# Hybrid layer: gated linear recurrence plus top-k sparse attention, then layer norm

A Trainium2 kernel in raw Bass, and a series of changes to it. Each change is traced through the code, then its result is given.

The kernel takes 512 tokens of width 1024 through 31 main weight units on PE, with float32 operands split into a high and a low part, and ScalarE or VectorE empties the two projection banks. Time is cut into quarters: each unit has four, and each engine issues its share of quarter `q` in program order. Branch B is top-k attention with 32 head-by-block items. Branch A is a gated recurrence over two pairs of heads, whose start quarters are the two entries of `Q_TREE`; each pair sends 12 tree items through two `log_bank` slots. Named semaphores order the engines, with waits written as running counts such as `5 * p + 5`.

## The inputs

The reference program's inputs, by name, type and shape:

~~~text
x: float32 [1, 512, 1024]
w_in: float32 [1, 1024, 6728]
b_in: float32 [1, 6728]
w_up_a: float32 [1, 512, 1024]
w_up_b: float32 [1, 512, 1024]
w_out: float32 [1, 1024, 1024]
lb_logits: float32 [1, 512]
norm_a_g: float32 [1, 512]
rel_bias: float32 [32, 8]
ln_g: float32 [1, 1024]
ln_b: float32 [1, 1024]
~~~

## The kernel

This version passes the check below. Parts that the changes do not touch are left out, as marked.

~~~python
from contextlib import ExitStack
import numpy as np
import concourse.bass as bass
from concourse import mybir
F32 = mybir.dt.float32
F32R = mybir.dt.float32r
I32 = mybir.dt.int32
ALU = mybir.AluOpType
ACT = mybir.ActivationFunctionType
P = 128
D_MODEL, SEQ, DEPTH = 1024, 512, 1
D_A = D_B = 512
HEADS_A, HEADS_B, HEADS_I = 4, 8, 8
TOPK = min(256, SEQ // 4)
BUCKETS, MAX_DISTANCE = 32, 128
ALPHA = (2 * DEPTH) ** 0.25
LN_EPS, RMS_EPS = 1e-5, 1e-6
KT = D_MODEL // P
TB = SEQ // P
UW = 256
QSCALE = 64 ** -0.5
WSCALE = HEADS_I ** -0.5
NEG = -1e30
TAKEN = -3e38
F_FLOOR = -40.0
SEG = 64
NSEG = SEQ // SEG
LEVELS = (64, 32, 16, 8, 4, 2, 1)
UNITS = ["kiwi", "qi0", "qi1", "zb0", "zb1", "za0", "za1", "qb0", "kb0", "vb0", "qb1", "kb1", "vb1",
         "ia0", "ia1", "fa0", "qa0", "fa1", "qa1", "ga0", "ga1", "ga2", "ga3",
         "gb0", "gb1", "up0", "gb2", "up1", "gb3", "up2", "up3"]
NMAIN = len(UNITS)
NOUT = 4
NU = NMAIN + NOUT
COLUMNS = {"qa": 0, "fa": 512, "ia": 1024, "za": 1536, "qb": 2048, "kb": 2560, "vb": 3072, "zb": 3584,
           "qi": 4096, "ki": 4608, "wi": 4672, "ga": 4680, "gb": 5704}
WKI = 64 + HEADS_I
NPROJ = [sum(not n.startswith("up") for n in UNITS[:u]) for u in range(NMAIN + 1)]
DOTS = [(b, h) for b in range(1, TB) for h in range(HEADS_I)]
ITEMS = [(b, 4 * g + h) for g in range(2) for b in range(TB) for h in range(4)]
GROUPS = [(g, b) for g in range(2) for b in range(TB)]
QK0 = len(DOTS)
TREE0 = QK0 + len(ITEMS)
N_CONSTS = 6
T5W = SEQ + P
TREE = [("diag", 0), ("diag", 1), ("lv", 0), ("128", 0), ("256", 0), ("256", 1),
        ("lv", 1), ("lv", 2), ("lv", 3), ("lv", 4), ("lv", 5), ("lv", 6)]
NTREE = len(TREE)
Q_DOTS = 4 * 3
Q_ITEM = [39 + i if i < 16 else 55 + 2 * (i - 16) // 3 for i in range(len(ITEMS))]
Q_GROUP = [Q_ITEM[4 * n + 3] + 3 for n in range(len(GROUPS))]
Q_TREE = (73, 83)
Q_MERGE = 4 * UNITS.index("gb0")
TURNS = sorted([(q + 1, 0, i) for i, q in enumerate(Q_ITEM)] + [(q, 1, n) for n, q in enumerate(Q_GROUP)])
TURNS = [t[1:] for t in TURNS]
ROUNDS = TOPK // 8
def topk_rounds():
    plan = {}
    for b, first, per in ((1, 17, 2), (2, 25, 2), (3, 33, 1.5)):
        for r in range(ROUNDS):
            plan.setdefault(first + int(r / per), []).append((b, r))
    return plan
def lvl_item(pair, lv):
    return TREE0 + NTREE * pair + TREE.index(("lv", lv))
def hybrid_kernel(nc, x_t, x_tok, w_units, w_kiwi, b_cols, b_ia, b_vb, lb_cols, g_cols, rel_bias,
                  ln_g, ln_b, one_hot, ident, causal, tree_masks, out):
    with ExitStack() as ctx:
        def sb(name, shape, dt=F32, stack=ctx):
            return stack.enter_context(nc.sbuf_tensor(name, shape, dt))
        def sem(name):
            return ctx.enter_context(nc.semaphore(name))
# ... lines 72 to 77 left out
        masks_sb = sb("masks_sb", [P, len(LEVELS), 64], I32)
        bias = sb("bias", [P, 2 * NMAIN])
        bias_q = sb("bias_q", [P, 2 * NMAIN])
        bias_ia, bias_vb = sb("bias_ia", [P, D_A]), sb("bias_vb", [P, D_B])
        w_idx = sb("w_idx", [P, TB, HEADS_I])
        lb = sb("lb", [P, 7, HEADS_A])
        g_a = sb("g_a", [P, HEADS_A])
        eps = sb("eps", [P, 2])
# ... lines 86 to 138 left out
        ps = [ctx.enter_context(nc.psum_tensor(f"bank{i}", [P, 512], F32)) for i in range(8)]
# ... lines 140 to 142 left out
        t5_rep = nc.dram_tensor("t5_rep", [P, HEADS_B, T5W], F32).ap()
# ... lines 144 to 176 left out
        def unit_width(u):
            return WKI if u < NMAIN and UNITS[u] == "kiwi" else UW
        def raw(u):
            w = unit_width(u)
            return w_raw[:, u % 2, 0:KT * w].rearrange("p (k n) -> p k n", k=KT)
        def split_target(u, over_x, ring):
            if NMAIN <= u < NMAIN + 2:
                c = (u - NMAIN) * UW
                return over_x[:, :, c:c + UW]
            return ring[:, u % 2, :, 0:unit_width(u)]
        def wait_split_target(eng, u):
            gb3, up2, up3 = (UNITS.index(n) for n in ("gb3", "up2", "up3"))
            last = {NMAIN: gb3, NMAIN + 1: gb3, NMAIN + 2: up2, NMAIN + 3: up3}.get(u, u - 2)
            if last >= 0:
                eng.wait_ge(part_done, 2 * last + (2 if last else 1))
        def wait_proj_out(eng, name, i):
            eng.wait_ge(proj_out[i], NPROJ[UNITS.index(name)] + 1)
        def wait_log_out(eng, idx):
            eng.wait_ge(log_out[idx % 2], idx // 2 + 1)
        def wait_turn_out(eng, idx):
            eng.wait_ge(turn_out[idx % 2], idx // 2 + 1)
        def item_turn(i):
            return TURNS.index((0, i))
        def group_turn(n):
            return TURNS.index((1, n))
        def wait_tree_out(eng, p):
            wait_log_out(eng, TREE0 + NTREE * (p + 1) - 2)
            wait_log_out(eng, TREE0 + NTREE * (p + 1) - 1)
        def wait_lvl_multiplied(eng, p, lv):
            eng.wait_ge(log_full, TREE0 + NTREE * p + TREE.index(("lv", lv)) + 1)
        def items_at(q):
            return [i for i in range(len(ITEMS)) if Q_ITEM[i] == q]
        def groups_at(q):
            return [n for n in range(len(GROUPS)) if Q_GROUP[n] == q]
        def rows(h):
            return slice(64 * (h % 2), 64 * (h % 2) + 64)
        def queries(b):
            return slice(b * P, b * P + P)
        def tree_at(q):
            return [(p, n) for p in range(2) for n in range(NTREE) if Q_TREE[p] + n // 2 == q]
        def flat(ap):
            return ap.rearrange("p a t -> p (a t)")
        def groups(tile, h):
            return tile.rearrange("p (n w) -> p n w", w=2 * h)
        def strided(base, dims):
            return bass.AP(base.tensor, base.offset, [list(base.ap[0])] + dims)
        def att_blocks(a, h=None):
            step = SEQ + P
            if h is None:
                return strided(att[:, a, 0, 0:P], [[step, TB], [1, P]])
            return strided(att[:, a, 0, h:P], [[step, TB], [2 * h, 64 // h], [1, h]])
        def z_part(n):
            return (z_b if n < 4 else z_a)[:, n % 4, :]
        def wait_dist(eng, p, lv):
            if lv % 2:
                eng.wait_ge(dist_dve, 3 * p + lv // 2 + 1)
            else:
                eng.wait_ge(dist_pool, 4 * p + lv // 2 + 1)
        def part_out_at(q):
            u, i = (q // 4 - 1, 1) if q % 4 == 0 else (q // 4, 0)
            if u < 0 or q % 2 or not UNITS[u][2:].isdigit():
                return None
            return UNITS[u][:2], 2 * int(UNITS[u][2]) + i
        def merged_at(q):
            part = part_out_at(q)
            return part[1] if part and part[0] == "up" else None
        def level_distance(engine, p, lv):
            h = LEVELS[lv]
            c = groups(flat(cum[:, 2 * p:2 * p + 2, :]), h)
            return engine.tensor_tensor(groups(dec[:, lv % 2, :], h), c,
                                        c[:, :, h - 1:h].broadcast_to([P, 2 * SEQ // (2 * h), 2 * h]), ALU.subtract)
# ... lines 248 to 281 left out
        def _(pe):
            def split_product(dst, a_hi, a_lo, b_hi, b_lo, first, last):
                nc.tensor.matmul(dst, a_hi, b_hi, start=first, stop=False)
                nc.tensor.matmul(dst, a_hi, b_lo, start=False, stop=False)
                return nc.tensor.matmul(dst, a_lo, b_hi, start=False, stop=last)
            def wait_piece(u, k):
                if k % 2 == 0:
                    pe.wait_ge(lo_done, 4 * u + k // 2 + 1)
                if u == 0:
                    pe.wait_ge(x_lo_done, k + 1)
            def wait_bank(u, i):
                if NPROJ[u]:
                    pe.wait_ge(proj_out[i], NPROJ[u])
# ... lines 295 to 316 left out
            def turn_wi():
                wait_proj_out(pe, "kiwi", 0)
                pe.wait_ge(early_in, 32)
                for t in range(TB):
                    mm = nc.tensor.transpose(proj_bank[1][:, t * HEADS_I:(t + 1) * HEADS_I], k_idx[64:WKI, queries(t)],
                                             id_sb[64:WKI, 64:WKI])
                mm.then_inc(part_done, 1)
# ... lines 324 to 341 left out
            def log_slot(idx):
                if idx >= 2:
                    wait_log_out(pe, idx - 2)
                return log_bank[idx % 2]
# ... lines 346 to 388 left out
            def turn_group(n):
                m = group_turn(n)
                pe.wait_ge(out_out[n % 2], n // 2 + 1)
                wait_turn_out(pe, m - 2)
                for c in range(2):
                    mm = nc.tensor.transpose(turn_bank[m % 2][:, queries(c)], o_tok[:, n % 2, queries(c)], id_sb[:])
                mm.then_inc(turn_full, 1)
            def tree(p, n):
# ... lines 397 to 399 left out
                if kind == "diag":
                    pe.wait_ge(k_done, 2 * (p + 1))
                    for t in range(TB):
                        mm = nc.tensor.matmul(dst[:, queries(t)], k_a[:, m, queries(t)],
# ... lines 404 to 442 left out
            def mean_square(h):
                i = len(TURNS) + h
                pe.wait_ge(sq_done, h + 1)
                wait_turn_out(pe, i - 2)
                nc.tensor.matmul(turn_bank[i % 2][:], ones_sb[:], square[:, h % 2, :], start=True,
                                 stop=True).then_inc(turn_full, 1)
# ... lines 449 to 469 left out
            def t5_table():
                pe.wait_ge(table_in, 32)
                for c in range(2):
                    mm = nc.tensor.matmul(turn_bank[c][0:HEADS_B, 0:T5W // 2], rel_sb[:],
                                          hot_sb[:, c * T5W // 2:(c + 1) * T5W // 2], start=True, stop=True)
                mm.then_inc(table_full, 1)
# ... lines 476 to 509 left out
        def _(act):
            def round_tiles(u, k):
                nc.scalar.activation(split_target(u, x_hi, w_hi)[:, k, :], raw(u)[:, k, :],
                                     ACT.Copy).then_inc(hi_done, 1)
            def split_hi(u, a):
                if u == 0:
                    act.wait_ge(w_in[0][0], 16)
                else:
                    act.wait_ge(w_in[u % 2][a], 16 * (u // 2 + (a == 0 or u % 2)))
                if a == 0:
                    wait_split_target(act, u)
                round_tiles(u, slice(4 * a, 4 * a + 4))
            def leave_bank(u, i):
                name = UNITS[u]
                kind = name[:2]
                if kind in ("vb", "ia", "up") or (name == "kiwi" and i == 1):
                    return
                act.wait_ge(part_done, 2 * u + i + 1)
                tile = 0 if name == "kiwi" else 2 * int(name[2]) + i
                c = 2 * u + i
                func, b_col, scale = ACT.Identity, bias[:, c:c + 1], 1.0
                if kind == "ki":
                    nc.scalar.activation(k_idx[0:WKI, :], proj_bank[0][0:WKI, :], ACT.Identity,
                                         bias=bias[0:WKI, c:c + 1]).then_inc(proj_out[0], 1)
                    nc.scalar.preload_act_table_set("sigmoid_and_others")
                    return
                elif kind == "qi":
                    dst = q_idx[:, tile, :]
                elif kind == "qb":
                    dst, b_col, scale = q_b[:, tile, :], bias_q[:, c:c + 1], QSCALE
                    act.wait_ge(bias_q_done, 1)
                elif kind == "kb":
                    dst = k_b[:, tile, :]
                elif kind in ("zb", "za"):
                    n = 2 * (u - UNITS.index("zb0")) + i
                    if n == 0:
                        act.wait_ge(x_lo_done, KT)
                    nc.scalar.activation(gate_a[:, n, :], proj_bank[i][:], ACT.Sigmoid, bias=b_col).then_inc(z_sig, 1)
                    return
                elif kind in ("fa", "qa"):
                    dst = (cum if kind == "fa" else q_a)[:, tile, :]
                    if name == "fa0" and i == 0:
                        act.wait_ge(pen_done, TB - 1)
                elif kind == "ga":
                    dst = gate_a[:, tile, :]
                    if tile == 0:
                        wait_proj_out(act, "za1", 0)
                        wait_proj_out(act, "za1", 1)
                else:
                    dst, func = g_b[:, tile % 4, :], ACT.Sigmoid
                    if tile == 0:
                        act.wait_ge(branch_a, HEADS_A)
                    elif tile >= 4:
                        act.wait_ge(mix_done, tile - 3)
                nc.scalar.activation(dst, proj_bank[i][:], func, bias=b_col, scale=scale).then_inc(proj_out[i], 1)
            def relu(i):
                b, h = DOTS[i]
                act.wait_ge(log_full, i + 1)
                if i >= 2:
                    act.wait_ge(relu_used, i - 1)
                n = (b + 1) * P
                nc.scalar.activation(relus[:, i % 2, 0:n], log_bank[i % 2][:, 0:n], ACT.Relu,
                                     scale=QSCALE).then_inc(log_out[i % 2], 1)
            def softmax_exp(i):
# ... lines 574 to 579 left out
                n = (b + 1) * P
                nc.scalar.activation(prob[:, i % 2, 0:n], logit[:, i % 2, 0:n], ACT.Exp,
                                     bias=nmax[:, i % 2:i % 2 + 1], scale=-1.0,
                                     accum_out=prob_sum[:, i // 4 % 2, h % 4:h % 4 + 1]).then_inc(exp_done, 1)
            def forget(p, n):
                act.wait_ge(f_dve, 4 * p + (1, 1, 2, 2, 4)[n])
                if n in (1, 3):
                    act.wait_ge(f_act, 5 * p + (1, 0, 3)[n - 1])
                if n == 0:
                    if p == 0:
                        act.wait_ge(lb_step, 4)
                        nc.scalar.activation(lb[:, 6, :], lb[:, 5, :], ACT.Ln, bias=1.0, scale=-1.0).then_inc(lb_log, 1)
                    nc.scalar.activation(dec[:, 0, :], dec[:, 0, :], ACT.Exp).then_inc(f_act, 1)
                elif n == 1:
                    nc.scalar.activation(dec[:, 0, :], dec[:, 0, :], ACT.Ln, bias=1.0).then_inc(f_act, 1)
                elif n == 2:
                    nc.scalar.activation(dec[:, 1, :], dec[:, 1, :], ACT.Exp, scale=-1.0).then_inc(f_act, 1)
                elif n == 3:
                    act.wait_ge(lb_log, 1)
                    for a in range(2):
                        c = slice(a * SEQ, a * SEQ + SEQ)
                        nc.scalar.activation(dec[:, 1, c], dec[:, 1, c], ACT.Ln, bias=1.0,
                                             scale=lb[:, 5, 2 * p + a:2 * p + a + 1]).then_inc(f_act, 1)
                else:
                    if p:
                        act.wait_ge(log_full, TREE0 + NTREE)
                        act.wait_ge(qk_done, 12)
                    for a in range(2):
                        nc.scalar.activation(k_a[:, a, :], k_c[:, 1, a * SEQ:a * SEQ + SEQ], ACT.Exp,
                                             bias=lb[:, 6, 2 * p + a:2 * p + a + 1]).then_inc(k_done, 1)
            def near_factors(p):
                act.wait_ge(cum_done, 2 * (p + 1))
                cp = cum[:, 2 * p:2 * p + 2, :]
                if p:
                    act.wait_ge(far_f_done, p)
                    wait_lvl_multiplied(act, 0, 0)
                    act.wait_ge(far_done, 6)
                nc.scalar.activation(far_g[:], cp[:, :, SEG - 1::SEG], ACT.Exp).then_inc(seg_decay, 1)
                nc.scalar.activation(q_r[:], cp, ACT.Exp).then_inc(rl_done, 1)
                wait_dist(act, p, 0)
                nc.scalar.activation(flat(k_l[:]), dec[:, 0, :], ACT.Exp).then_inc(rl_done, 1)
            def level_factors(p, lv):
                wait_dist(act, p, lv)
                h = LEVELS[lv]
                v = groups(dec[:, lv % 2, :], h)
                nc.scalar.activation(v[:, :, h:2 * h], v[:, :, h:2 * h], ACT.Exp).then_inc(fac_done, 1)
                nc.scalar.activation(v[:, :, 0:h], v[:, :, 0:h], ACT.Exp, scale=-1.0).then_inc(fac_done, 1)
            def tree_copy(p, n):
                kind, m = TREE[n]
# ... lines 629 to 644 left out
            def squares(h):
                act.wait_ge(recur_done, h + 1)
                if h >= 2:
                    act.wait_ge(branch_a, h - 1)
                nc.scalar.activation(square[:, h % 2, :], out_bank[h % 2][:], ACT.Square).then_inc(sq_done, 1)
            def inverse_rms(h):
                i = len(TURNS) + h
                act.wait_ge(turn_full, i + 1)
                nc.scalar.activation(square[:, h % 2, :], turn_bank[i % 2][:], ACT.Ln,
                                     bias=eps[:, 0:1]).then_inc(turn_out[i % 2], 1)
                wait_turn_out(act, i)
                nc.scalar.activation(square[:, h % 2, :], square[:, h % 2, :], ACT.Exp,
                                     scale=-0.5).then_inc(rms_done, 1)
            def round_merged(m):
                act.wait_ge(mix_done, m + 1)
                nc.scalar.activation(m_hi[:, m, :], mix[:, m % 2, :], ACT.Copy).then_inc(m_hi_done, 1)
            def side(q):
                for i in range(2 * (q - Q_DOTS), 2 * (q - Q_DOTS) + 2):
                    if 0 <= i < len(DOTS):
                        relu(i)
                for i in items_at(q):
                    softmax_exp(i)
                for p, n in tree_at(q + 1):
                    if TREE[n][0] == "lv" and TREE[n][1]:
                        level_factors(p, TREE[n][1])
                for p in range(2):
                    at = q - Q_TREE[p]
                    if at == -5:
                        forget(p, 0)
                        forget(p, 1)
                    if at == -4:
                        forget(p, 2)
                        forget(p, 3)
                    if at == -3:
                        forget(p, 4)
                        near_factors(p)
                for p, n in tree_at(q):
                    tree_copy(p, n)
                for h in range(HEADS_A):
                    if q == Q_TREE[h // 2] + 7:
                        squares(h)
                    if q == Q_TREE[h // 2] + 8:
                        inverse_rms(h)
            act.dma_start(w_raw[:, 0, 0:KT * WKI], w_kiwi).then_inc(w_in[0][0], 16)
            act.dma_start(bias[:], b_cols).then_inc(early_in, 16)
            act.dma_start(id_sb[:], ident).then_inc(early_in, 16)
            split_hi(0, 0)
            split_hi(0, 1)
            act.dma_start(rel_sb[:], rel_bias).then_inc(table_in, 16)
            act.dma_start(hot_sb[:], one_hot).then_inc(table_in, 16)
            for dst, src in ((lb[:, 0, :], lb_cols), (g_a[:], g_cols), (causal_sb[:], causal), (masks_sb[:], tree_masks),
                             (bias_ia[:], b_ia.partition_broadcast(P)), (bias_vb[:], b_vb.partition_broadcast(P))):
                act.dma_start(dst, src).then_inc(consts_in, 16)
# ... lines 698 to 701 left out
            for q in range(4 * NMAIN):
# ... lines 703 to 711 left out
                if q == Q_ITEM[0] - 2:
                    nc.scalar.preload_act_table_set("natural_log_exp_and_others")
                    act.wait_ge(lb_step, 1)
                    nc.scalar.activation(lb[:, 2, :], lb[:, 1, :], ACT.Exp).then_inc(lb_exp, 1)
                if q == Q_MERGE:
                    nc.scalar.preload_act_table_set("sigmoid_and_others")
# ... lines 718 to 736 left out
            for t in range(TB):
                act.wait_ge(y_aggr, t + 1)
                nc.scalar.activation(rstd[:, t, 0:1], aggr[:, t, 1:2], ACT.Ln, bias=eps[:, 1:2]).then_inc(ln_log, 1)
                act.wait_ge(ln_log, t + 1)
                nc.scalar.activation(rstd[:, t, 1:2], rstd[:, t, 0:1], ACT.Exp, scale=-0.5).then_inc(ln_rstd, 1)
        @block.vector
        def _(dve):
            steps = [0]
            def link(ins):
                steps[0] += 1
                ins.then_inc(dve_step, 1)
                dve.wait_ge(dve_step, steps[0])
            def split_x(k):
                dve.wait_ge(x_in[k], 16)
                nc.vector.tensor_copy(x_hi[:, k, :], x_raw[:, k, :]).then_inc(x_hi_done, 1)
                dve.wait_ge(x_hi_done, k + 1)
                nc.vector.tensor_tensor(x_lo[:, k, :], x_raw[:, k, :], x_hi[:, k, :].bitcast(F32),
                                        ALU.subtract).then_inc(x_lo_done, 1)
            def lower_bound():
                nc.vector.tensor_tensor(lb[:, 1, :], lb[:, 0, :], lb[:, 0, :], ALU.subtract).then_inc(lb_step, 1)
                dve.wait_ge(lb_exp, 1)
                nc.vector.reciprocal(lb[:, 3, :], lb[:, 2, :]).then_inc(lb_step, 1)
                dve.wait_ge(lb_step, 2)
                nc.vector.tensor_tensor(lb[:, 4, :], lb[:, 2, :], lb[:, 3, :], ALU.mult).then_inc(lb_step, 1)
                dve.wait_ge(lb_step, 3)
                nc.vector.tensor_tensor(lb[:, 5, :], lb[:, 4, :], lb[:, 4, :], ALU.subtract).then_inc(lb_step, 1)
                dve.wait_ge(lb_step, 4)
            def leave_bank(u, i):
                name = UNITS[u]
                kind = name[:2]
                if kind in ("vb", "ia"):
                    n = int(name[2])
                    c = slice(n * UW, n * UW + UW)
                    if kind == "ia":
                        dve.wait_ge(rep_out, 16)
                    dve.wait_ge(part_done, 2 * u + i + 1)
                    row = (bias_vb if kind == "vb" else bias_ia)[:, c].unsqueeze(1).broadcast_to([P, 2, UW])
                    nc.vector.tensor_tensor((v_b if kind == "vb" else v_a)[:, 2 * i:2 * i + 2, c],
                                            proj_bank[i][:].rearrange("p (t n) -> p t n", t=2), row,
                                            ALU.add).then_inc(proj_out[i], 1)
                elif kind in ("zb", "za"):
                    n = 2 * (u - UNITS.index("zb0")) + i
                    dve.wait_ge(z_sig, n + 1)
                    nc.vector.scalar_tensor_tensor(out=z_part(n), in0=proj_bank[i][:],
                                                   scalar=bias[:, 2 * u + i:2 * u + i + 1], in1=gate_a[:, n, :],
                                                   op0=ALU.add, op1=ALU.mult).then_inc(proj_out[i], 1)
                elif name == "kiwi" and i == 1:
                    dve.wait_ge(part_done, 2 * u + 2)
                    nc.vector.tensor_scalar(
                        w_idx[:], proj_bank[1][:, 0:TB * HEADS_I].rearrange("p (t h) -> p t h", t=TB),
                        WSCALE, None, ALU.mult).then_inc(proj_out[1], 1)
                    nc.vector.tensor_copy(k_idx[64:P, :], k_idx[0:64, :]).then_inc(k_twice, 1)
            def add_score(i):
# ... lines 790 to 807 left out
            def topk_round(b, r):
                link(nc.vector.max(best8[:], score[b][:]))
                link(nc.vector.match_replace(score[b][:], best8[:], score[b][:], TAKEN))
                if r == ROUNDS - 1:
                    nc.vector.tensor_scalar(pen[b][:], score[b][:], TAKEN, NEG, ALU.not_equal,
                                            ALU.mult).then_inc(pen_done, 1)
            def move_probs(i):
                b, h = ITEMS[i]
# ... lines 816 to 832 left out
            def divide_group(n):
# ... lines 834 to 840 left out
                nc.vector.tensor_tensor(o_tok[:, n % 2, :].rearrange("p (h d) -> p h d", h=4),
                                        out_bank[n % 2][:, 0:256].rearrange("p (h d) -> p h d", h=4),
                                        prob_rcp[:, n % 2, :].unsqueeze(2).broadcast_to([P, 4, 64]),
                                        ALU.mult).then_inc(out_out[n % 2], 1)
            def gate_group(n):
                g, b = GROUPS[n]
# ... lines 847 to 853 left out
                nc.vector.tensor_tensor(z, turn_bank[m % 2][:, 0:256].rearrange("p (c t) -> p c t", c=2), z,
                                        ALU.mult).then_inc(turn_out[m % 2], 1)
            def forget(p, n):
                f = flat(cum[:, 2 * p:2 * p + 2, :])
                if n == 0:
                    if p == 0:
                        dve.wait_ge(pv_done, len(ITEMS))
                    else:
                        dve.wait_ge(qk_done, 12)
                    for name in (f"fa{p}", f"qa{p}"):
                        wait_proj_out(dve, name, 0)
                        wait_proj_out(dve, name, 1)
                    nc.vector.scalar_tensor_tensor(out=dec[:, 0, :], in0=f, scalar=-1.0, in1=f, op0=ALU.mult,
                                                   op1=ALU.min).then_inc(f_dve, 1)
                    nc.vector.tensor_scalar(dec[:, 1, :], f, F_FLOOR, None, ALU.max).then_inc(f_dve, 1)
                else:
                    if p:
                        dve.wait_ge(log_full, TREE0 + NTREE)
                    log_sig = k_c[:, 0, :]
                    dve.wait_ge(f_act, 5 * p + 2)
                    nc.vector.scalar_tensor_tensor(out=log_sig, in0=f, scalar=0.0, in1=dec[:, 0, :], op0=ALU.min,
                                                   op1=ALU.subtract).then_inc(f_dve, 1)
                    dve.wait_ge(f_dve, 4 * p + 3)
                    nc.vector.tensor_tensor(k_c[:, 1, :], log_sig, f, ALU.subtract).then_inc(f_dve, 1)
                    dve.wait_ge(f_dve, 4 * p + 4)
                    dve.wait_ge(f_act, 5 * p + 5)
                    link(nc.vector.tensor_tensor(log_sig, log_sig, dec[:, 1, :], ALU.add))
                    dve.wait_ge(reset_set, 2)
                    for a in range(2):
                        nc.vector.tensor_tensor_scan(cum[:, 2 * p + a, :], reset[:], log_sig[:, a * SEQ:a * SEQ + SEQ],
                                                     0.0, ALU.mult, ALU.add).then_inc(cum_done, 1)
            def near_products(p):
                dve.wait_ge(rl_done, 2 * p + 2)
                dve.wait_ge(k_done, 2 * (p + 1))
                nc.vector.tensor_tensor(q_r[:], q_r[:], q_a[:, 2 * p:2 * p + 2, :], ALU.mult).then_inc(near_done, 1)
                nc.vector.tensor_tensor(k_l[:], k_l[:], k_a[:], ALU.mult).then_inc(near_done, 1)
            def far_products(p):
                dve.wait_ge(near_done, 2 * p + 2)
                dve.wait_ge(far_f_done, p + 1)
                if p:
                    dve.wait_ge(log_full, TREE0 + NTREE)
                for kind, (src, quad0) in enumerate(((k_l, 0), (q_r, 2))):
                    for a in range(2):
                        s4 = src[:, a, :].rearrange("p (b s t) -> p b s t", b=2, t=SEG)[:, :, quad0:quad0 + 2, :]
                        f4 = far_f[:, kind, a, :].rearrange("p (b s) -> p b s", b=2)
                        nc.vector.tensor_tensor(far[:, kind, a, :].rearrange("p (b s t) -> p b s t", b=2, t=SEG), s4,
                                                f4.unsqueeze(3).broadcast_to([P, 2, 2, SEG]),
                                                ALU.mult).then_inc(far_done, 1)
                for kind, (src, half) in enumerate(((k_l, 0), (q_r, 256)), 2):
                    s4 = src[:, :, half:half + 256].rearrange("p a (s t) -> p a s t", t=SEG)
                    nc.vector.tensor_tensor(far[:, kind, :, :].rearrange("p a (s t) -> p a s t", t=SEG), s4,
                                            far_f[:, kind, :, :].unsqueeze(3).broadcast_to([P, 2, 4, SEG]),
                                            ALU.mult).then_inc(far_done, 1)
            def distance(p, lv):
                if lv > 1:
                    dve.wait_ge(qk_done, 2 * (6 * p + lv - 2))
                level_distance(nc.vector, p, lv).then_inc(dist_dve, 1)
            def level_products(p, lv):
# ... lines 912 to 919 left out
                nc.vector.tensor_tensor(flat(q_c[:, ring]).rearrange("p (n t) -> p n t", t=h), v[:, :, h:2 * h],
                                        q[:, :, h:2 * h], ALU.mult).then_inc(qk_done, 1)
                nc.vector.tensor_tensor(groups(k_c[:, ring, :], h)[:, :, 0:h], v[:, :, 0:h], k[:, :, 0:h],
                                        ALU.mult).then_inc(qk_done, 1)
            def tree_place(p, n):
                kind, m = TREE[n]
# ... lines 926 to 930 left out
                if kind == "diag":
                    if p:
                        dve.wait_ge(recur_done, m + 1)
                    nc.vector.tensor_tensor(att_blocks(m), bank[:].rearrange("p (t n) -> p t n", t=TB),
                                            id_sb[:].unsqueeze(1).broadcast_to([P, TB, P]),
                                            ALU.mult).then_inc(log_out[idx % 2], 1)
                    return
                h = LEVELS[m]
# ... lines 939 to 948 left out
            def link_level(p, lv):
                wait_log_out(dve, TREE0 + NTREE * p + TREE.index(("lv", lv - 1)))
            def gate_branch_a(h):
# ... lines 952 to 955 left out
                root = square[:, h % 2, :]
                nc.vector.tensor_tensor(root, out_bank[h % 2][:], root, ALU.mult).then_inc(out_out[h % 2], 1)
                dve.wait_ge(out_out[h % 2], len(GROUPS) // 2 + h // 2 + 1)
                nc.vector.scalar_tensor_tensor(out=z_a[:, h, :], in0=root, scalar=g_a[:, h:h + 1], in1=z_a[:, h, :],
                                               op0=ALU.mult, op1=ALU.mult).then_inc(branch_a, 1)
            def split_branches(j):
                z = z_a if j < 2 else z_b
                dve.wait_ge(branch_a, HEADS_A)
                dve.wait_ge(o_hi_done, j + 1)
                nc.vector.tensor_tensor(flat(o_lo[:, 2 * j:2 * j + 2, :]), flat(z[:, 2 * j % 4:2 * j % 4 + 2, :]),
                                        flat(o_hi[:, 2 * j:2 * j + 2, :]).bitcast(F32),
                                        ALU.subtract).then_inc(o_lo_done, 1)
            def merge(m):
# ... lines 969 to 976 left out
                mx, gb = mix[:, m % 2, :], g_b[:, m % 4, :]
                nc.vector.tensor_tensor(mx, up_bank[fa][:], gate_a[:, m, :], ALU.mult).then_inc(up_out[fa], 1)
                nc.vector.tensor_tensor(gb, up_bank[fb][:], gb, ALU.mult).then_inc(up_out[fb], 1)
                dve.wait_ge(up_out[fa], m // 2 + 1)
                dve.wait_ge(up_out[fb], m // 2 + 1)
                nc.vector.tensor_tensor(mx, mx, gb, ALU.add).then_inc(mix_done, 1)
                dve.wait_ge(m_hi_done, m + 1)
                nc.vector.tensor_tensor(m_lo[:, m, :], mx, m_hi[:, m, :].bitcast(F32),
                                        ALU.subtract).then_inc(m_lo_done, 1)
            def residual(t, half):
                c = slice(half * 512, half * 512 + 512)
                dve.wait_ge(y_full, TB * half + t + 1)
                dve.wait_ge(res_in[t], 16)
                link(nc.vector.scalar_tensor_tensor(out=y_sb[:, t, c], in0=x_res[:, t, c], scalar=ALPHA,
                                                    in1=y_bank[half][t][:], op0=ALU.mult, op1=ALU.add))
                link(nc.vector.bn_stats(stats[:, t, half, :], y_sb[:, t, c]))
            def side(q):
                u, j = q // 4, q % 4
                if j == 0 and u >= 1:
                    leave_bank(u - 1, 1)
                if j == 2:
                    leave_bank(u, 0)
                for i in range(2 * (q - Q_DOTS), 2 * (q - Q_DOTS) + 2):
                    if 0 <= i < len(DOTS):
                        add_score(i)
                for n in groups_at(q):
                    divide_group(n)
                for i in items_at(q - 1):
                    move_probs(i)
                for n in groups_at(q):
                    gate_group(n)
                for i in items_at(q):
                    logits(i)
                for b, r in rounds.get(q, ()):
                    topk_round(b, r)
                for p in range(2):
                    at = q - Q_TREE[p]
                    if at == -5:
                        forget(p, 0)
                    if at == -4:
                        forget(p, 1)
                    if at == -2:
                        near_products(p)
                    if at == -1:
                        far_products(p)
                    if at == 0:
                        distance(p, 1)
                    if at == 2:
                        level_products(p, 1)
                        distance(p, 3)
                        level_products(p, 2)
                    if at == 3:
                        level_products(p, 3)
                        distance(p, 5)
                        level_products(p, 4)
                    if at == 4:
                        level_products(p, 5)
                        level_products(p, 6)
                for p, n in tree_at(q):
                    tree_place(p, n)
                for h in range(HEADS_A):
                    if q == Q_TREE[h // 2] + 8:
                        gate_branch_a(h)
                if Q_MERGE <= q < Q_MERGE + 4:
                    split_branches(j)
                m = merged_at(q)
                if m is not None:
                    merge(m)
            for k in range(KT):
                split_x(k)
            dve.wait_ge(early_in, 32)
            nc.vector.tensor_scalar(bias_q[:], bias[:], QSCALE, None, ALU.mult).then_inc(bias_q_done, 1)
            for q in range(4 * NMAIN):
                side(q)
# ... lines 1051 to 1060 left out
            for t in range(TB):
# ... lines 1062 to 1066 left out
                for c in (slice(0, 512), slice(512, 1024)):
                    y = y_sb[:, t, c]
                    link(nc.vector.scalar_tensor_tensor(out=y, in0=y, scalar=aggr[:, t, 0:1], in1=ln_gb[:, 0, c],
                                                        op0=ALU.subtract, op1=ALU.mult))
                    nc.vector.scalar_tensor_tensor(out=y, in0=y, scalar=rstd[:, t, 1:2], in1=ln_gb[:, 1, c],
                                                   op0=ALU.mult, op1=ALU.add).then_inc(y_done, 1)
        @block.gpsimd
        def _(pool):
            nc.gpsimd.memset(ones_sb[:], 1.0 / P)
            nc.gpsimd.memset(eps[:, 0:1], RMS_EPS)
            nc.gpsimd.memset(eps[:, 1:2], LN_EPS).then_inc(pool_set, 1)
            def split_lo(u, j):
                pool.wait_ge(hi_done, 2 * u + j // 2 + 1)
                k = slice(2 * j, 2 * j + 2)
                nc.gpsimd.tensor_tensor(split_target(u, x_lo, w_lo)[:, k, :], raw(u)[:, k, :],
                                        split_target(u, x_hi, w_hi)[:, k, :].bitcast(F32),
                                        ALU.subtract).then_inc(lo_done, 1)
            def bias_and_penalty(i):
                b, h = ITEMS[i]
                if i == 0:
                    pool.wait_ge(t5_in, 16)
                    pool.wait_ge(consts_in, 16 * N_CONSTS)
                if h == 0 and b:
                    pool.wait_ge(pen_done, b)
                if i >= 2:
                    pool.wait_ge(exp_done, i - 1)
                n = (b + 1) * P
                nc.gpsimd.tensor_tensor(logit[:, i % 2, 0:n], t5[:, h, SEQ - n:SEQ], pen[b][:] if b else causal_sb[:],
                                        ALU.add).then_inc(logit_pre, 1)
            def make_reset():
                pool.wait_ge(pv_done, len(ITEMS))
                nc.gpsimd.memset(far_f[:], 1.0)
                nc.gpsimd.memset(reset[:], 1.0).then_inc(reset_set, 1)
                pool.wait_ge(reset_set, 1)
                nc.gpsimd.memset(reset[:, 0:SEQ:SEG], 0.0).then_inc(reset_set, 1)
            def end_distance(p):
                pool.wait_ge(cum_done, 2 * (p + 1))
                c = flat(cum[:, 2 * p:2 * p + 2, :]).rearrange("p (s t) -> p s t", t=SEG)
                nc.gpsimd.tensor_tensor(dec[:, 0, :].rearrange("p (s t) -> p s t", t=SEG),
                                        c[:, :, SEG - 1:SEG].broadcast_to([P, 2 * NSEG, SEG]), c,
                                        ALU.subtract).then_inc(dist_pool, 1)
            def far_factors(p):
                pool.wait_ge(seg_decay, p + 1)
                if p:
                    pool.wait_ge(far_done, 6)
                n = 7 * p
                g = far_g
                for dst, src in ((far_f[:, 0, :, 0:4:2], g[:, :, 1:8:4]), (far_f[:, 1, :, 1:4:2], g[:, :, 2:8:4]),
                                 (far_f[:, 2, :, 2:3], g[:, :, 3:4]), (far_f[:, 3, :, 1:2], g[:, :, 4:5])):
                    n += 1
                    nc.gpsimd.tensor_copy(dst, src).then_inc(far_f_step, 1)
                for dst, x, y in ((far_f[:, 2, :, 1:2], far_f[:, 2, :, 2:3], g[:, :, 2:3]),
                                  (far_f[:, 3, :, 2:3], far_f[:, 3, :, 1:2], g[:, :, 5:6]),
                                  (far_f[:, 2, :, 0:1], far_f[:, 2, :, 1:2], g[:, :, 1:2])):
                    pool.wait_ge(far_f_step, n)
                    n += 1
                    nc.gpsimd.tensor_tensor(dst, x, y, ALU.mult).then_inc(far_f_step, 1)
                pool.wait_ge(far_f_step, n)
                nc.gpsimd.tensor_tensor(far_f[:, 3, :, 3:4], far_f[:, 3, :, 2:3], g[:, :, 6:7],
                                        ALU.mult).then_inc(far_f_done, 1)
            def distance(p, lv):
                if lv == 2:
                    pool.wait_ge(rl_done, 2 * p + 2)
                else:
                    pool.wait_ge(qk_done, 2 * (6 * p + lv - 2))
                level_distance(nc.gpsimd, p, lv).then_inc(dist_pool, 1)
            def side(q):
                j = q % 4
# ... lines 1135 to 1174 left out
def tree_level_masks():
    key, n = np.arange(P)[:, None], np.arange(64)[None, :]
    return np.stack([(key // (2 * h) == n // h) & (key % (2 * h) < h) for h in LEVELS], 1).astype(np.int32)
def kernel(**inputs):
# ... lines 1179 to 1182 left out
    def unit(rows_by_tile):
        return rows_by_tile.reshape(KT, P, -1).transpose(1, 0, 2).reshape(P, -1)
# ... lines 1185 to 1212 left out
    args = [nc.dram_tensor(f"in_{k}", v.shape, mybir.dt.from_np(v.dtype), kind="ExternalInput").ap()
            for k, v in arrays.items()]
    out = nc.dram_tensor("out_0", (TB, P, D_MODEL), F32, kind="ExternalOutput").ap()
# ... lines 1216 to 1219 left out
~~~

## The check

Each version is built for the chip and then run in the instruction-level simulator with its race detector on. The run must end, and the outputs must be finite and agree with the reference within bounds. A version can fail by a data race (a PSUM bank conflict among them), a semaphore race, a deadlock, NaN or inf, wrong values, a read of memory that it has not written, or a refusal by the build. The simulator fills memory that was never written with NaN and refuses most reads of bytes that still belong to an earlier tile.

## Change 1, to the kernel above

~~~diff
--- before.py
+++ after.py
@@ -49,7 +49,7 @@
 Q_DOTS = 4 * 3
 Q_ITEM = [39 + i if i < 16 else 55 + 2 * (i - 16) // 3 for i in range(len(ITEMS))]
 Q_GROUP = [Q_ITEM[4 * n + 3] + 3 for n in range(len(GROUPS))]
-Q_TREE = (73, 83)
+Q_TREE = (73, 81)
 Q_MERGE = 4 * UNITS.index("gb0")
 TURNS = sorted([(q + 1, 0, i) for i, q in enumerate(Q_ITEM)] + [(q, 1, n) for n, q in enumerate(Q_GROUP)])
 TURNS = [t[1:] for t in TURNS]
~~~

The change moves the second entry of `Q_TREE` from 83 to 81, so pair 1 starts eight quarters after pair 0. Two things are to be checked: whether VectorE issues `level_products(0, 6)` before `forget(1, 0)` waits for `qk_done` 12, and whether `log_full` can reach `TREE0 + NTREE` before `forget(1, 1)` holds back VectorE's remaining `tree_place` calls of pair 0.

VectorE's `side(q)` loops `for p in range(2)`, so pair 0 goes first within a quarter. With 73 for pair 0, `level_products(0, 1)` and `(0, 2)` fall in quarter 75, levels 3 and 4 in quarter 76, levels 5 and 6 in quarter 77. Each call adds 2 to `qk_done`. With 81 for pair 1, `at == -5` puts `forget(1, 0)` in quarter 76, behind levels 3 and 4. It starts with `dve.wait_ge(qk_done, 12)`, and the four calls issued so far give 4 × 2 = 8.

The missing 4 counts belong to levels 5 and 6, which VectorE itself issues one quarter later. The Trainium skill's PSUM page calls the VectorE queue strict FIFO, so they cannot pass the wait that needs them.

`forget(1, 1)`, with its `log_full` count of 56 + 12 = 68, stands in quarter 77 ahead of `tree_place(0, 8)` and `tree_place(0, 9)`. VectorE never gets there. It stops at 8 of 12, ScalarE's `forget(1, 0)` never sees `f_dve` 5, and the kernel deadlocks.

Verdict: it deadlocks.

Result: the version deadlocked.

~~~text
DeadlockException: Deadlock detected!
simulate(): machine quiescent with 9 timeline(s) still parked — deadlock:
  Core 0: DVE waits for an instruction of its own.
  Core 0: DVE is stuck at I-4296 (EventSemaphore, just before kernel.py:866): qk_done (Sem176) is 8 and must be >= 12. DVE I-4310 (TensorTensor, kernel.py:920) would add 1, but comes 11 instructions after this wait, on the same engine; 15 more instructions would add to it.
  Core 0: PL is stuck at I-4899 (TensorTensor, kernel.py:1081): hi_done (Sem134) is 41 and must be >= 42. ACT I-3344 (Activation, kernel.py:512) would add 1, but comes 3 instructions after I-3339, where ACT is stuck; 28 more instructions would add to it.
[cut]
~~~

## Change 2, to the kernel above

This one passes the check and is taken as given; a later change starts from it.

~~~diff
--- before.py
+++ after.py
@@ -49,7 +49,7 @@
 Q_DOTS = 4 * 3
 Q_ITEM = [39 + i if i < 16 else 55 + 2 * (i - 16) // 3 for i in range(len(ITEMS))]
 Q_GROUP = [Q_ITEM[4 * n + 3] + 3 for n in range(len(GROUPS))]
-Q_TREE = (73, 83)
+Q_TREE = (75, 84)
 Q_MERGE = 4 * UNITS.index("gb0")
 TURNS = sorted([(q + 1, 0, i) for i, q in enumerate(Q_ITEM)] + [(q, 1, n) for n, q in enumerate(Q_GROUP)])
 TURNS = [t[1:] for t in TURNS]
@@ -761,6 +761,7 @@
                 dve.wait_ge(lb_step, 3)
                 nc.vector.tensor_tensor(lb[:, 5, :], lb[:, 4, :], lb[:, 4, :], ALU.subtract).then_inc(lb_step, 1)
                 dve.wait_ge(lb_step, 4)
+                nc.vector.tensor_scalar(lb[:, 6, :], lb[:, 5, :], -1.0, 1.0, ALU.mult, ALU.add).then_inc(lb_step, 1)
             def leave_bank(u, i):
                 name = UNITS[u]
                 kind = name[:2]
@@ -870,7 +871,7 @@
                     if p:
                         dve.wait_ge(log_full, TREE0 + NTREE)
                     log_sig = k_c[:, 0, :]
-                    dve.wait_ge(f_act, 5 * p + 2)
+                    dve.wait_ge(f_act, 6 * p + 2)
                     nc.vector.scalar_tensor_tensor(out=log_sig, in0=f, scalar=0.0, in1=dec[:, 0, :], op0=ALU.min,
                                                    op1=ALU.subtract).then_inc(f_dve, 1)
                     dve.wait_ge(f_dve, 4 * p + 3)
~~~

## Change 3, to the kernel above

This one passes the check and is taken as given; a later change starts from it.

~~~diff
--- before.py
+++ after.py
@@ -49,7 +49,7 @@
 Q_DOTS = 4 * 3
 Q_ITEM = [39 + i if i < 16 else 55 + 2 * (i - 16) // 3 for i in range(len(ITEMS))]
 Q_GROUP = [Q_ITEM[4 * n + 3] + 3 for n in range(len(GROUPS))]
-Q_TREE = (73, 83)
+Q_TREE = (74, 83)
 Q_MERGE = 4 * UNITS.index("gb0")
 TURNS = sorted([(q + 1, 0, i) for i, q in enumerate(Q_ITEM)] + [(q, 1, n) for n, q in enumerate(Q_GROUP)])
 TURNS = [t[1:] for t in TURNS]
~~~

## Change 4, on top of change 2

~~~diff
--- before.py
+++ after.py
@@ -49,7 +49,7 @@
 Q_DOTS = 4 * 3
 Q_ITEM = [39 + i if i < 16 else 55 + 2 * (i - 16) // 3 for i in range(len(ITEMS))]
 Q_GROUP = [Q_ITEM[4 * n + 3] + 3 for n in range(len(GROUPS))]
-Q_TREE = (75, 84)
+Q_TREE = (74, 83)
 Q_MERGE = 4 * UNITS.index("gb0")
 TURNS = sorted([(q + 1, 0, i) for i, q in enumerate(Q_ITEM)] + [(q, 1, n) for n, q in enumerate(Q_GROUP)])
 TURNS = [t[1:] for t in TURNS]
~~~

The change moves `Q_TREE` from (75, 84) to (74, 83), so both pairs run one quarter earlier. Two things are to be checked: whether the `f_act` wait for `6 * p + 2` in VectorE's `forget(1, 1)` is met by ScalarE work that needs nothing VectorE issues later, and whether `pv_done` and the `proj_out` counts for `fa0` and `qa0` can arrive before `forget(0, 0)` blocks VectorE.

ScalarE's `forget` raises `f_act` five times per pair, so pair 1 starts from 5. Stages 0 and 1, quarter 78, make it 7, and stage 2, quarter 79, makes it 8 = `6 * p + 2`. VectorE's `forget(1, 1)` waits for that in quarter 79. Stage 2 needs `f_dve` 6, given by VectorE's `forget(1, 0)` in quarter 78 after `level_products(0, 6)` of the same quarter. ScalarE's `tree_copy(0, 8)` and `(0, 9)` lie between, and VectorE's `tree_place` calls for those items also precede `forget(1, 1)`. Stage 3 then needs `f_dve` 6 and `f_act` 8 and brings the count to 10 for the later wait.

`forget(0, 0)` is in quarter 69. `pv_done` must be 32; item 31 has `Q_ITEM` 65, so `softmax_exp(31)` is at 65 and `move_probs(31)` at 66. `proj_out` must be 16 for `fa0` and 17 for `qa0`. ScalarE empties those banks, and `part_out_at` puts the last part at quarter 68. Their one VectorE count is `pen_done` 3, whose last round is at 33 + int(15 / 1.5) = 43. All of it precedes the block.

Verdict: it passes the check.

Result: the version passed the check.

## Change 5, on top of change 3

This one passes the check and is taken as given; later changes start from it.

~~~diff
--- before.py
+++ after.py
@@ -49,7 +49,7 @@
 Q_DOTS = 4 * 3
 Q_ITEM = [39 + i if i < 16 else 55 + 2 * (i - 16) // 3 for i in range(len(ITEMS))]
 Q_GROUP = [Q_ITEM[4 * n + 3] + 3 for n in range(len(GROUPS))]
-Q_TREE = (74, 83)
+Q_TREE = (75, 84)
 Q_MERGE = 4 * UNITS.index("gb0")
 TURNS = sorted([(q + 1, 0, i) for i, q in enumerate(Q_ITEM)] + [(q, 1, n) for n, q in enumerate(Q_GROUP)])
 TURNS = [t[1:] for t in TURNS]
~~~

## Change 6, on top of change 5

~~~diff
--- before.py
+++ after.py
@@ -876,7 +876,7 @@
                     dve.wait_ge(f_dve, 4 * p + 3)
                     nc.vector.tensor_tensor(k_c[:, 1, :], log_sig, f, ALU.subtract).then_inc(f_dve, 1)
                     dve.wait_ge(f_dve, 4 * p + 4)
-                    dve.wait_ge(f_act, 5 * p + 5)
+                    dve.wait_ge(f_act, 6 * p + 5)
                     link(nc.vector.tensor_tensor(log_sig, log_sig, dec[:, 1, :], ALU.add))
                     dve.wait_ge(reset_set, 2)
                     for a in range(2):
~~~

The change raises the count of `f_act` that VectorE's `forget(p, 1)` awaits before its `log_sig` addition from `5 * p + 5` to `6 * p + 5`. Two things are to be checked: whether ScalarE's increments of `f_act` can reach that count for both pairs while VectorE waits, and whether both halves of `dec[:, 1, :]` hold their `Ln` results when the addition reads them.

ScalarE's `forget` raises `f_act` once each in stages 0, 1 and 2 and, in stage 3, once per half `a`. That is 5 per pair: 5 after pair 0 and 10 after pair 1. Stage 4 raises `k_done` instead. VectorE's new wait asks for 5 when p = 0, which is met, and for 11 when p = 1. VectorE stands at it in `forget(1, 1)`, quarter 80, with `f_act` at 10 and no stage left to raise it.

The two `Ln` calls of stage 3 write the halves of `dec[:, 1, :]` and bring `f_act` to 9 and 10, so the data are complete at 10; the eleventh count stands for no write. ScalarE goes on through `forget(1, 4)`, whose `f_dve` 8 VectorE gave before its wait, and in `near_factors(1)` waits for `cum_done` 4. That stands at 2 from pair 0, and the two scans that would add the rest are behind VectorE's wait. Pool's `end_distance(1)` waits for the same 4. VectorE waits for a count nobody gives, the other engines wait for VectorE directly or in turn, and the kernel deadlocks.

Verdict: it deadlocks.

Result: the version deadlocked.

~~~text
DeadlockException: Deadlock detected!
simulate(): machine quiescent with 7 timeline(s) still parked — deadlock:
  Core 0: DVE is stuck at I-4331 (TensorTensor, kernel.py:880): forget_act (Sem163) is 10 and must be >= 11. Everything found on this core that adds to it has run; ACT I-3366 (Activation, kernel.py:601) is the last in program order.
  Core 0: PE is stuck at I-2016 (EventSemaphore, just before kernel.py:440): log_out0 (Sem140) is 33 and must be >= 34. ACT I-3417 (Activation, kernel.py:642) would add 1, but comes 25 instructions after I-3376, where ACT is stuck; 6 more instructions would add to it.
[cut]
~~~
